# A change to a kernel

A Trainium2 kernel in raw Bass. Each change is traced through the code before it is run; then its result is given, and at the end why.

## The inputs

From the reference program:

~~~python
D_MODEL = 1024
BATCH = 1
SEQ = 2048
DEPTH = 1
D_MIX = D_MODEL
D_GLA = D_MIX // 2
D_CONV = D_MIX - D_GLA
GLA_HEADS = 4
GLA_DV = D_GLA // GLA_HEADS
GLA_DK = GLA_DV // 2
GLA_DQK = GLA_HEADS * GLA_DK
GLA_LOWRANK = 16
GATE_NORMALIZER = 16.0
CHUNK = 64
CONF_KERNEL = 31
CONF_GROUPS = 4
FFN_HIDDEN = 2816
FFN_KERNEL = 3
N_MOD = 6
EPS = 1e-6
SPLITS = (GLA_DQK, 2 * GLA_DQK, 2 * GLA_DQK + D_GLA, 2 * GLA_DQK + 2 * D_GLA,
          2 * GLA_DQK + 2 * D_GLA + GLA_LOWRANK)
IN_COLS = 2 * GLA_DQK + 2 * D_GLA + GLA_LOWRANK + 2 * D_CONV
kernel_name = "hymba_gla_conformer_convffn_adaln"
_drawn_inputs = setup_inputs
def setup_inputs(seed: int = 0) -> dict:
    key = jax.random.key(seed)
    ks = jax.random.split(key, 22)
    def nrm(k, shape, scale):
        return jax.random.normal(k, shape, jnp.float32) * scale
    F2 = 2 * FFN_HIDDEN
    return {
        "x": nrm(ks[0], (BATCH, SEQ, D_MODEL), 1.0),
        "c": nrm(ks[1], (BATCH, D_MODEL), 1.0),
        "ada_w": nrm(ks[2], (DEPTH, D_MODEL, N_MOD * D_MODEL), D_MODEL ** -0.5),
        "ada_b": nrm(ks[3], (DEPTH, N_MOD * D_MODEL), 0.02),
        "norm1_g": 1.0 + nrm(ks[4], (DEPTH, D_MODEL), 0.02),
        "w_in": nrm(ks[5], (DEPTH, D_MODEL, IN_COLS), D_MODEL ** -0.5),
        "w_alpha": nrm(ks[6], (DEPTH, GLA_LOWRANK, GLA_DQK), GLA_LOWRANK ** -0.5),
        "b_alpha": nrm(ks[7], (DEPTH, GLA_DQK), 0.1),
        "gla_norm_g": 1.0 + nrm(ks[8], (DEPTH, GLA_DV), 0.02),
        "conf_dw_w": nrm(ks[9], (DEPTH, CONF_KERNEL, D_CONV), CONF_KERNEL ** -0.5),
        "conf_dw_b": nrm(ks[10], (DEPTH, D_CONV), 0.02),
        "conf_gn_g": 1.0 + nrm(ks[11], (DEPTH, D_CONV), 0.02),
        "conf_gn_b": nrm(ks[12], (DEPTH, D_CONV), 0.02),
        "conf_pw_w": nrm(ks[13], (DEPTH, D_CONV, D_CONV), D_CONV ** -0.5),
        "conf_pw_b": nrm(ks[14], (DEPTH, D_CONV), 0.02),
        "w_out": nrm(ks[15], (DEPTH, D_MIX, D_MODEL), D_MIX ** -0.5),
        "norm2_g": 1.0 + nrm(ks[16], (DEPTH, D_MODEL), 0.02),
        "w_up": nrm(ks[17], (DEPTH, D_MODEL, F2), D_MODEL ** -0.5),
        "ffn_dw_w": nrm(ks[18], (DEPTH, FFN_KERNEL, F2), FFN_KERNEL ** -0.5),
        "ffn_dw_b": nrm(ks[19], (DEPTH, F2), 0.02),
        "w_down": nrm(ks[20], (DEPTH, FFN_HIDDEN, D_MODEL), FFN_HIDDEN ** -0.5),
        "final_g": 1.0 + nrm(ks[21], (D_MODEL,), 0.02),
    }
def setup_inputs(seed=0):
    import zlib
    import numpy as np
    out = dict(_drawn_inputs(seed))
    spreads = {}
    factors = {'norm1_g': 3.88,
     'gla_norm_g': 7.395,
     'conf_dw_b': 27.143,
     'conf_gn_g': 64.0,
     'conf_gn_b': 64.0,
     'conf_pw_b': 57.264,
     'norm2_g': 13.232,
     'ffn_dw_b': 14.087,
     'final_g': 7.694}
    for name, (base, spread) in spreads.items():
        noise = np.random.default_rng([zlib.crc32(name.encode()), seed]).standard_normal(out[name].shape)
        drawn = base * np.exp(spread * noise) if base else spread * noise
        out[name] = __import__('jax').numpy.asarray(drawn.astype(out[name].dtype))
    for name, factor in factors.items():
        out[name] = (out[name] * factor).astype(out[name].dtype)
    return out
~~~

## The kernel

This version passes the check below. Parts that the changes do not touch are left out, as marked.

~~~python
from contextlib import ExitStack
import concourse.bass as bass
from concourse import mybir
F32 = mybir.dt.float32
F32R = mybir.dt.float32r
U8 = mybir.dt.uint8
ALU = mybir.AluOpType
ACT = mybir.ActivationFunctionType
P = 128
SEQ, D = 2048, 1024
KD = D // P
HALF = 1024
NHALF = SEQ // HALF
TT = HALF // P
NB = HALF // 512
CHUNK = 64
NCH = HALF // CHUNK
HEADS, DK, DV = 4, 64, 128
LOWRANK = 16
# ... lines 20 to 33 left out
S_U = 1
S_QK = 9
S_V = 13
S_G = 17
S_PW = 21
S_OUT = 25
S_FFN = 33
NSLAB = S_FFN + 3 * HT
PER = dict(
    raw_in0=16 * NSLAB // 3, raw_in1=16 * NSLAB // 3, raw_in2=16 * NSLAB // 3,
# ... lines 44 to 50 stand in the diff
    v_tr=4, v_ready=4, qk_in=4,
    sc_zero=1, sckt_done=TT, sckt_read=TT, kv_done=TT, state_ready=2 * TT, o_done=TT,
    o_sq=8, o_scaled=8, o_ss=4, o_ln=2, o_rstd=4, o_gated=4,
    cent_done=4, cent_sq=4, cent_out=4, var_done=4, gn_ln=4, gn_rstd=4, gn_done=4, gn_silu=4, pwin_hi=4, pwin_lo=4,
# ... lines 55 to 61 left out
def build(nc, x, c, ada_w, ada_b, norm1_g, w_in, w_alpha, b_alpha, gla_norm_g, conf_dw_w, conf_dw_b,
          conf_gn_g, conf_gn_b, conf_pw_w, conf_pw_b, w_out, norm2_g, w_up, ffn_dw_w, ffn_dw_b, w_down,
          final_g, out):
    with ExitStack() as ctx:
        def sb(name, shape, dt=F32):
            return ctx.enter_context(nc.sbuf_tensor(name, shape, dt))
        sem = {n: ctx.enter_context(nc.semaphore(n)) for n in PER}
        once = {n: ctx.enter_context(nc.semaphore(n)) for n in (
            "vec_in", "ident_zero", "ident_ready", "mask_one", "mask_tri", "mask_ready", "ones_set", "center_ready",
            "consts_set", "vec_tr", "vec_ready", "c_in", "c_silu", "mod_acc", "mod_sum", "mod_ready", "scale_ready",
            "alpha_in", "ada_in0", "ada_in1", "ada_in2")}
        def at(name, h, k, passed=0):
            const = h * PER[name] + k + CREDIT.get(name, 0)
            return sem[name], passed + const if const else passed
        arena_at = -(-nc.sbuf_base // 32) * 32
        arena = sb("arena", [P, 15650])
        act_hi = sb("act_hi", [P, KD, HALF], F32R)
        act_lo = sb("act_lo", [P, KD, HALF], F32R)
        resid = sb("resid", [P, TT, D])
# ... lines 81 to 85 left out
        ones = sb("ones", [P, P])
# ... lines 87 to 91 left out
        mod = sb("mod", [P, 6 * KD])
        scale1 = sb("scale1", [P, KD])
        scale2 = sb("scale2", [P, KD])
        alpha = sb("alpha", [LOWRANK, 256])
        c_col = sb("c_col", [P, KD])
        stat = sb("stat", [P, 2 * TT])
# ... lines 98 to 102 left out
        c_act = sb("c_act", [P, KD])
        def view(at_, n):
            return arena[:, at_:at_ + n]
        q_in = view(0, 2048).rearrange("p (a t) -> p a t", a=2)
# ... lines 107 to 110 left out
        conv_buf = [view(10240 + i * USLOT, USLOT) for i in range(5)]
        scanmask = q_st[:, 2, :]
        a_lr = q_st[:, 0, :]
        cum = resid[:, 4:6, :]
        v_tok = resid[:, 0:4, :].rearrange("p a b -> p (a b)").rearrange("p (t c) -> p t c", t=TT)
        gate = resid[:, 4:8, :]
        def over(name, at_):
            return nc.alloc_sbuf_tensor_at(name, [P, 2, HALF], F32R, offset=arena_at + 4 * at_)
        pwin_hi = [over("pwin_hi0", 4096), over("pwin_hi1", 8192)]
        pwin_lo = [over("pwin_lo0", 6144), over("pwin_lo1", 0)]
        UB = 1026
        s_at = 4 * UB + 3072
        xhat = [view(t * D if t < 6 else s_at + 4096 + (t - 6) * D, D) for t in range(TT)]
        final_row = view(s_at + 4096 + 2048, D)
        u_buf = [[view((2 * b + i) * UB, UB) for i in range(2)] for b in range(2)]
        c_buf = [view(4 * UB + i * 1024, 1024) for i in range(2)]
        gt2_row = view(4 * UB + 2048, 1024)
# ... lines 128 to 137 left out
        ps = [ctx.enter_context(nc.psum_tensor(f"ps{i}", [P, 1024], F32)) for i in range(4)]
# ... lines 139 to 144 left out
        def slab_src(s):
            if s >= S_OUT:
                w, col = w_out2, (s - S_OUT) * P
            elif s >= S_PW:
                w, col = pw2, (s - S_PW) * P
            elif s >= S_QK:
                w, col = w_in2, (s - S_QK) * P
            elif s >= S_U:
                i = (s - S_U) // 2
                w, col = w_in2, (COL_UVAL if (s - S_U) % 2 else COL_UGATE) + i * P
# ... lines 155 to 159 left out
        ADA_N = 256
        ADA_1, ADA_ALL = 2 * D // ADA_N, 6 * D // ADA_N
        def ada_buf(n):
            if n < ADA_1:
                buf = view((6144, 8192, 13320)[n % 3], 2048)
            else:
                t = (0, 2, 6)[n % 3]
# ... lines 167 to 182 stand in the diff
        @block.sync
        def _(sp):
            sp.dma_start(c_col[:, :], c.rearrange("o (p k) -> (o p) k", p=P)).then_inc(once["c_in"], 16)
            ada_v = ada2.rearrange("(p k) n -> p k n", p=P)
            def load_ada(n):
                if n >= 3:
                    sp.wait_ge(once["mod_acc"], KD * (n - 2))
                sp.dma_start(ada_buf(n), ada_v[:, :, n * ADA_N:(n + 1) * ADA_N]).then_inc(once[f"ada_in{n % 3}"], 16)
            for n in range(3):
                load_ada(n)
            sp.dma_start(vec_rows(0)[0:8, :], rows(norm1_g)).then_inc(once["vec_in"], 16)
            sp.dma_start(vec_rows(0)[8:16, :], rows(norm2_g)).then_inc(once["vec_in"], 16)
            sp.dma_start(vec_rows(0)[16:64, :], rows(ada_b)).then_inc(once["vec_in"], 16)
            sp.dma_start(vec_rows(0)[64:65, :], gla_norm_g).then_inc(once["vec_in"], 16)
            sp.dma_start(vec_rows(0)[65:67, :], rows(b_alpha)).then_inc(once["vec_in"], 16)
            for n, v in enumerate((conf_dw_b, conf_gn_g, conf_gn_b, conf_pw_b)):
                sp.dma_start(vec_rows(0)[67 + 4 * n:71 + 4 * n, :], rows(v)).then_inc(once["vec_in"], 16)
            sp.dma_start(vec_rows(0)[83:127, :], rows(ffn_dw_b)).then_inc(once["vec_in"], 16)
            sp.dma_start(vec_rows(1)[0:124, :], conf_dw_w[0].rearrange("k (a p) -> (k a) p", p=P)).then_inc(once["vec_in"], 16)
            ffn_rows = ffn_dw_w[0].rearrange("k (a p) -> (k a) p", p=P)
            sp.dma_start(vec_rows(2)[0:88, :], ffn_rows[0:88, :]).then_inc(once["vec_in"], 16)
            sp.dma_start(vec_rows(3)[0:44, :], ffn_rows[88:132, :]).then_inc(once["vec_in"], 16)
            sp.dma_start(alpha[:, :], w_alpha[0]).then_inc(once["alpha_in"], 16)
            for n in range(3, ADA_1):
                load_ada(n)
            def load(h, s, slot, src, k=0, n=1024):
                sp.wait_ge(*at("split_done", h, s - 2, k))
                dst = raw[slot][:, 0:n]
                if len(src.shape) == 3:
                    dst = dst.rearrange("p (k n) -> p k n", n=P)
                sp.dma_start(dst, src).then_inc(sem[f"raw_in{slot}"], 16)
            up_v = w_up2.rearrange("(k p) n -> p k n", p=P)
            for h in range(NHALF):
                for s in range(S_FFN):
                    load(h, s, s % 3, slab_src(s), n=512 if S_PW <= s < S_OUT else 1024)
                    if h == 0 and 2 <= s < 10:
                        for i in range(2):
                            load_ada(ADA_1 + 2 * (s - 2) + i)
# ... lines 221 to 227 left out
                up(0, S_FFN, 0)
                with sp.Fori(0, NG // 2) as gg:
                    for b in range(2):
# ... lines 231 to 237 stand in the diff
        def _(pool):
            pool.sem_inc(sem["split_done"], CREDIT["split_done"])
            nc.gpsimd.memset(ident[:, :], 0.0).then_inc(once["ident_zero"], 1)
# ... lines 241 to 252 left out
            def split(h, s, k, kr, n=1024, down=None, downs=0):
                slot = s % 3
                pool.wait_ge(*at(f"raw_in{slot}", h, 16 * (s // 3 + 1), kr * 16))
                r = raw[slot][:, 0:n]
                if down is not None:
                    nc.gpsimd.tensor_tensor(r, r, gt2_row, ALU.mult).then_inc(sem["down_scaled"], 1)
                    pool.wait_ge(*at("down_scaled", h, down + 1, downs))
                pool.wait_ge(*at("slab_done", h, s - 2, k))
                pool.sem_inc(sem["slot_taken"], 1)
                nc.gpsimd.tensor_scalar(w_hi[slot][:, 0:n], r, 1.0, 0.0, ALU.mult, ALU.add).then_inc(sem["split_hi"], 1)
# ... lines 263 to 284 stand in the diff
                        s0 = S_FFN + 4 + 6 * b
                        for i in range(4):
                            split(h, s0 + i, gg * 12, gg * 4)
                        for i in range(4, 6):
                            split(h, s0 + i, gg * 12, gg * 4, down=2 * b + i - 4, downs=gg * 4)
                for i in range(2):
                    split(h, NSLAB - 2 + i, 0, 0, down=HT - 2 + i)
# ... lines 292 to 294 left out
        def _(pe):
            for n in ("slab_done", "y_tr", "down_done"):
                pe.sem_inc(sem[n], CREDIT[n])
            mm = nc.tensor.matmul
            pe.wait_ge(once["vec_in"], 13 * 16)
            pe.wait_ge(once["ident_ready"], 1)
            for n, r in enumerate((127, 124, 88, 44)):
                last = nc.tensor.transpose(ps[3][:, n * P:n * P + r], vec_rows(n)[0:r, :], ident[0:r, 0:r])
            last.then_inc(once["vec_tr"], 1)
            def mod_sum(first, last):
                for n in range(first, last):
# ... lines 306 to 312 stand in the diff
            def norm_transposes(h, w, blk):
# ... lines 314 to 320 stand in the diff
                    for t in range(4):
                        last = nc.tensor.transpose(dst[:, t * P:(t + 1) * P],
                                                   xhat[4 * blk + t][:, k * P:(k + 1) * P], ident[:, :])
                    last.then_inc(sem["norm_tr"], 1)
            def act_in(k):
                return act_hi[:, k, :], act_lo[:, k, :]
            def pw_in(k):
                return pwin_hi[k // 2][:, k % 2, :], pwin_lo[k // 2][:, k % 2, :]
            def project(dst, slot, K, src=act_in, ready=(), between=None):
                wh = w_hi[slot][:, :].rearrange("p (k n) -> p k n", n=P)
                wl = w_lo[slot][:, :].rearrange("p (k n) -> p k n", n=P)
                for nb in range(NB):
                    if nb and between is not None:
                        between()
                    cols = slice(nb * 512, nb * 512 + 512)
                    for k in range(K):
                        if (nb, k) in ready:
                            pe.wait_ge(*ready[nb, k])
                        hi, lo = src(k)
                        mm(dst[:, cols], wh[:, k, :], hi[:, cols], start=(k == 0), stop=False)
                        mm(dst[:, cols], wh[:, k, :], lo[:, cols], start=False, stop=False)
                        last = mm(dst[:, cols], wl[:, k, :], hi[:, cols], start=False, stop=(k == K - 1))
                last.then_inc(sem["slab_done"], 1)
            def slab(h, s, ready=(), between=None):
# ... lines 345 to 351 stand in the diff
                for t in range(TT):
                    last = nc.tensor.transpose(dst[:, t * P:(t + 1) * P], src[:, t * P:(t + 1) * P], ident[:, :])
                last.then_inc(sem[done], 1)
# ... lines 355 to 367 left out
            def scores(h, tt):
# ... lines 369 to 371 left out
                for head in range(HEADS):
                    hp, hd = head // 2, head % 2
                    d = slice(64 * hd, 64 * hd + 64)
                    mm(ps[2][:, hd * 512 + hp * P:hd * 512 + hp * P + P], k_in[d, hp, tok], q_in[d, hp, tok],
                       start=True, stop=True)
                for hp in range(2):
                    last = nc.tensor.transpose(ps[2][:, (2 + hp) * P:(3 + hp) * P], k_out[:, hp, tok], ident[:, :])
                last.then_inc(sem["sckt_done"], 1)
            def keys_values(h, tt):
# ... lines 381 to 383 left out
                for par in range(2):
                    t = slice(64 * par, 64 * par + 64)
                    for head in range(HEADS):
                        hp, hd = head // 2, head % 2
                        last = mm(ps[3][64 * hd:64 * hd + 64, par * 512 + hp * P:par * 512 + hp * P + P],
                                  k_out[t, hp, tt * P + 64 * hd:tt * P + 64 * hd + 64], v_tok[t, tt, head * DV:(head + 1) * DV],
                                  start=True, stop=True)
                last.then_inc(sem["kv_done"], 1)
            def outputs(h, tt):
# ... lines 393 to 395 left out
                for hp in range(2):
                    at_ = tt % 4 * 2 * P
                    dst = ps[hp][:, at_:at_ + 2 * P].rearrange("p (d q) -> p d q", d=2)
                    for hd in range(2):
                        head = 2 * hp + hd
                        mm(dst[:, hd, :], v_tok[:, tt, head * DV:(head + 1) * DV], sc_sb[tt % 2][:, hd, hp, :],
                           start=(hd == 0), stop=False)
                    for ch in (2 * tt, 2 * tt + 1):
                        st = state0 if ch == 0 else state[:, ch % 4]
                        last = mm(dst[:, :, ch % 2 * CHUNK:(ch % 2 + 1) * CHUNK], st[:, hp, :],
                                  q_st[:, 2 * hp:2 * hp + 2, ch * CHUNK:(ch + 1) * CHUNK], start=False, stop=(ch % 2 == 1))
                last.then_inc(sem["o_done"], 1)
            def over_partitions(dst, weights, src, done):
                for nb in range(NB):
                    cols = slice(nb * 512, nb * 512 + 512)
                    last = mm(dst[:, cols], weights[:, :], src[:, cols], start=True, stop=True)
                last.then_inc(sem[done], 1)
# ... lines 413 to 421 left out
            def variance(h, i):
                pe.wait_ge(*at("cent_sq", h, i + 1))
                if i < 2:
                    pe.wait_ge(*at("cent_out", h, i + 1))
                else:
                    pe.wait_ge(*at("o_scaled", h, 8))
                over_partitions(ps[i % 2 + (2 if i < 2 else 0)], ones, t_buf[i % 2], "var_done")
            def o_squares(h, head):
# ... lines 430 to 434 left out
                over_partitions(ps[2 + head % 2], ones, (q_in if head < 2 else k_in)[:, head % 2, :], "o_ss")
            def normed_ready(h, w):
                return {(nb, k): at("h_lo", h, w * 16 + 8 * nb + k + 1) for nb in range(NB) for k in range(KD)}
            def up(h, s, k, ht, b, ready=(), between=None):
                for i in range(2):
                    pe.wait_ge(*at("split_done", h, s + i + 1, k))
                    pe.wait_ge(*at("pfree0" if i else "pfree1", h, (17 if i else 16) + b, ht))
                    project(ps[0 if i else 1], (s + i) % 3, KD, ready=() if i else ready,
                            between=None if i else between)
            def down(h, s, k, par, g, g0):
                pe.wait_ge(*at("split_done", h, s + 2, k))
                pe.wait_ge(*at("s_lo", h, 2 * g0 + 2, g * 2))
                for tt in range(TT):
                    pe.wait_ge(*at("down_added", h, g0 * TT + tt - 1, g * TT))
                    tok = slice(tt * P, (tt + 1) * P)
                    for nb in range(2):
                        dst = ps[2 + tt % 2][:, nb * 512:(nb + 1) * 512]
                        cols = slice(nb * 512, (nb + 1) * 512)
                        for b in range(2):
                            wh, wl = w_hi[(s + b) % 3], w_lo[(s + b) % 3]
                            mm(dst, s_hi[par][:, b, tok], wh[:, cols], start=(b == 0), stop=False)
                            mm(dst, s_hi[par][:, b, tok], wl[:, cols], start=False, stop=False)
                            last = mm(dst, s_lo[par][:, b, tok], wh[:, cols], start=False, stop=(b == 1))
                            if (tt, nb, b) == (TT - 1, 1, 0):
                                last.then_inc(sem["slab_done"], 1)
                    last.then_inc(sem["down_done"], 1)
                pe.wait_ge(*at("down_done", h, g0 * TT + TT, g * TT))
                pe.sem_inc(sem["slab_done"], 1)
            for h in range(NHALF):
# ... lines 464 to 466 left out
                slab(h, S_A, ready=normed_ready(h, 0), between=lambda: norm_transposes(h, 0, 1))
                slab(h, S_U)
                pe.wait_ge(once["alpha_in"], 16)
                pe.wait_ge(*at("pfree0", h, 1))
                for a in range(2):
                    for nb in range(NB):
                        cols = slice(nb * 512, nb * 512 + 512)
                        last = mm(ps[2 + a][:, cols], alpha[:, a * P:(a + 1) * P], a_lr[0:LOWRANK, cols],
                                  start=True, stop=True)
# ... lines 476 to 484 stand in the diff
                        centered(h, 0)
                        centered(h, 1)
                    if s == S_G + 2:
                        variance(h, 0)
                        variance(h, 1)
                pe.wait_ge(*at("qk_in", h, 4))
                pe.wait_ge(*at("v_ready", h, 4))
                pe.wait_ge(*at(pf(S_PW - 1)[0], h, pf(S_PW - 1)[1] + 1))
                pe.wait_ge(*at(pf(S_PW - 2)[0], h, pf(S_PW - 2)[1] + 1))
                pe.wait_ge(*at("gn_ln", h, 2))
# ... lines 495 to 498 left out
                        scores(h, tt + 1)
                    outputs(h, tt)
# ... lines 501 to 511 stand in the diff
                slab(h, S_PW + 2)
                slab(h, S_PW + 3)
                pe.wait_ge(*at("o_lo", h, 4))
                for s in range(S_OUT, S_FFN):
                    slab(h, s, ready={(0, 4): at("pwout_lo", h, 3), (0, 7): at("pwout_lo", h, 4)} if s == S_OUT else ())
# ... lines 517 to 520 left out
                up(h, S_FFN, 0, 0, 0, ready=normed_ready(h, 1), between=lambda: norm_transposes(h, 1, 1))
                pe.wait_ge(*at("gt2_diag", h, 1))
                pe.wait_ge(*at("hs_ready", h, 32))
                for nb in range(2):
                    last = mm(ps[3][:, nb * 512:nb * 512 + 512], ones[:, :], gt2_row[:, nb * 512:nb * 512 + 512],
                              start=True, stop=True)
                last.then_inc(sem["gt2_tr"], 1)
                up(h, S_FFN + 2, 0, 0, 1)
                pe.wait_ge(*at("gt2_ready", h, 1))
                with pe.Fori(0, NG // 2) as gg:
                    for p in range(2):
                        for b in range(2):
                            up(h, S_FFN + 4 + 6 * p + 2 * b, gg * 12, gg * 4, 2 * p + 2 + b)
                        down(h, S_FFN + 8 + 6 * p, gg * 12, p, gg * 2, p)
                down(h, NSLAB - 2, 0, (NG - 1) % 2, 0, NG - 1)
        @block.scalar
# ... lines 537 to 551 stand in the diff
            A(fw[:, 0:88], ps[3][:, 2 * P:2 * P + 88], ACT.Copy)
            A(fw[:, 88:132], ps[3][:, 3 * P:3 * P + 44], ACT.Copy).then_inc(once["vec_ready"], 1)
            act.wait_ge(once["vec_ready"], 1)
            act.wait_ge(once["consts_set"], 1)
            def squares(h, w, tiles):
                for t in tiles:
                    n = w * TT + t
                    if n:
                        act.wait_ge(*at("sumsq", h, n))
                    if w == 0 and t % 2 == 0:
                        act.wait_ge(*at(f"x_in{t // 2}", h, 16))
                    dst = (junk, t_buf[1][:, 0:EARLY], t_buf[0][:, 0:D - EARLY])[w]
                    src = (xhat[t], resid[:, t, 0:EARLY], resid[:, t, EARLY:D])[w]
                    A(dst, src, ACT.Square, accum_out=stat[:, w // 2 * TT + t:w // 2 * TT + t + 1]).then_inc(sem["sumsq"], 1)
            def rstd(h, n, cols, source):
                act.wait_ge(*source)
                lo, hi = cols
                A(stat[:, TT + lo:TT + hi], stat[:, lo:hi], ACT.Ln, bias=eps_col[:, 0:1], scale=1.0 / D).then_inc(sem["ln_done"], 1)
                act.wait_ge(*at("ln_done", h, n))
# ... lines 571 to 576 stand in the diff
                for b in range(2):
                    for t in range(4 * b, 4 * b + 4):
                        act.wait_ge(*at("down_added", h, (NG - 1) * TT + t + 1))
                        if t:
                            act.wait_ge(*at("final_sq", h, t))
                        A(junk, resid[:, t, :], ACT.Square, accum_out=fstat[:, t:t + 1]).then_inc(sem["final_sq"], 1)
# ... lines 583 to 594 left out
            def free(s, ins):
                ins.then_inc(sem[pf(s)[0]], 1)
            def sigmoid(h, i):
                s = S_U + 2 * i
# ... lines 599 to 602 left out
            for h in range(NHALF):
                if h == 0:
                    x_rstd(0)
                act.wait_ge(once["scale_ready"], 1)
                act.wait_ge(once["mask_ready"], 1)
# ... lines 608 to 614 stand in the diff
                    A(q_in[:, a, :], ps[2 + a][:, :], ACT.Abs, bias=b)
                    ins = A(k_in[:, a, :], ps[2 + a][:, :], ACT.Identity, bias=b)
                ins.then_inc(sem["z_read"], 1)
# ... lines 618 to 627 left out
                A(k_out, k_out, ACT.Exp, scale=1.0 / GATE)
                cum_c = cum.rearrange("p a (c t) -> p a c t", t=CHUNK)
                A(decay[:, :, :], cum_c[:, :, :, CHUNK - 1], ACT.Exp, scale=1.0 / GATE)\
# ... lines 631 to 637 stand in the diff
                    A(v_tok[:, :, i * DV:(i + 1) * DV], ps[2 + i % 2][:, :].rearrange("p (t c) -> p t c", t=TT),
                      ACT.Copy).then_inc(sem["v_ready"], 1)
                act.wait_ge(*at("u_split", h, 8))
# ... lines 641 to 657 left out
                def gn_rstd(first):
                    for i in (first, first + 1):
                        act.wait_ge(*at("var_done", h, i + 1))
                        A(t_buf[i % 2], ps[i % 2 + (2 if i < 2 else 0)][:, :], ACT.Ln, bias=eps_col[:, 0:1])\
                            .then_inc(sem["gn_ln"], 1)
                    for i in (first, first + 1):
                        act.wait_ge(*at("gn_ln", h, i + 1))
# ... lines 665 to 684 left out
                def o_rstd(first):
                    for head in (first, first + 1):
                        act.wait_ge(*at("o_ss", h, head + 1))
                        ins = A(ps[2 + head % 2][:, :], ps[2 + head % 2][:, :], ACT.Ln, bias=eps_col[:, 0:1])
                    ins.then_inc(sem["o_ln"], 1)
                    act.wait_ge(*at("o_ln", h, first // 2 + 1))
                    for head in (first, first + 1):
# ... lines 692 to 714 left out
                for m in range(KD):
# ... lines 716 to 718 left out
                    if m == KD - 1:
                        act.wait_ge(*at("sumsq", h, 2 * TT))
                    free(s, A(t_buf[m % 2], ps[s % 2][:, :], ACT.Copy, scale=mod[:, 16 + m:17 + m]))
                    if m == KD - 2:
                        act.wait_ge(*at("y_added", h, EARLY // P))
                        squares(h, 1, range(TT))
                act.wait_ge(*at("y_added", h, KD))
                squares(h, 2, range(TT))
                rstd(h, 3, (0, TT), at("sum_all", h, 1))
                modulate(h, 1, scale2, 24)
                def conv_in(s, k, ht, b):
                    for i in range(2):
# ... lines 731 to 734 left out
                        u, src = u_buf[b % 2][i], ps[0 if i else 1]
                        A(u[:, 0:2], ffn_halo[:, bass.ds(n, 1), :].rearrange("p a t -> p (a t)"), ACT.Copy).then_inc(sem["u_in"], 1)
                        act.wait_ge(*at("u_in", h, 2 * b + i + 1, ht * 2))
                        A(u[:, 2:UB], src[:, :], ACT.Copy)
                        A(ffn_halo[:, bass.ds(n, 1), :].rearrange("p a t -> p (a t)"), src[:, HALF - 2:HALF], ACT.Copy)
                        A(c_buf[i], src[:, :], ACT.Identity, scale=fw[:, bass.ds(n + 4 * HT, 1)],
# ... lines 741 to 743 left out
                conv_in(S_FFN, 0, 0, 0)
                act.wait_ge(*at("gt2_tr", h, 1))
                A(gt2_row, ps[3][:, :], ACT.Copy).then_inc(sem["gt2_ready"], 1)
                conv_in(S_FFN + 2, 0, 0, 1)
                with act.Fori(0, NG // 2) as gg:
                    for p in range(2):
                        for b in range(2):
                            conv_in(S_FFN + 4 + 6 * p + 2 * b, gg * 12, gg * 4, 2 * p + 2 + b)
                act.wait_ge(*at("s_lo", h, HT))
                act.wait_ge(*at("down_done", h, (NG - 1) * TT))
                if h < NHALF - 1:
                    load_x(h + 1)
                act.dma_start(final_row, final_g.partition_broadcast(P)).then_inc(sem["fg_in"], 16)
                if h < NHALF - 1:
# ... lines 758 to 761 left out
        def _(dve):
            V = nc.vector
            for n in ("h_lo", "conv_ready", "down_added", "y_added", "pwout_lo"):
                dve.sem_inc(sem[n], CREDIT[n])
            V.memset(ones[:, :], 1.0 / P).then_inc(once["ones_set"], 1)
# ... lines 767 to 769 left out
            V.memset(eps_col[:, :], EPS).then_inc(once["consts_set"], 1)
            dve.wait_ge(once["ident_ready"], 1)
            dve.wait_ge(once["ones_set"], 1)
# ... lines 773 to 798 stand in the diff
            def split(h, hi, lo, src, name, n, passed=0):
                V.tensor_copy(hi, src).then_inc(sem[name + "_hi"], 1)
                dve.wait_ge(*at(name + "_hi", h, n, passed))
                V.tensor_tensor(lo, src, hi.bitcast(F32), ALU.subtract).then_inc(sem[name + "_lo"], 1)
            def split_norm(h, w):
                for j in range(16):
                    blk, k = j // 8, j % 8
                    cols = slice(blk * 512, blk * 512 + 512)
                    dve.wait_ge(*at("hs_ready", h, w * 16 + j + 1))
                    split(h, act_hi[:, k, cols], act_lo[:, k, cols], hs[j % 2], "h", w * 16 + j + 1)
            def mod_ready(first, src, scale, col, gain):
                n = src.shape[1]
                V.scalar_tensor_tensor(mod[:, first:first + n], src, float(P), vecs[:, V_ADAB + first:V_ADAB + first + n],
                                       ALU.mult, ALU.add)\
                    .then_inc(once["mod_ready"], 1)
                dve.wait_ge(once["mod_ready"], 2 if first else 1)
                V.scalar_tensor_tensor(scale[:, :], mod[:, col:col + 8], 1.0, vecs[:, gain:gain + 8], ALU.add, ALU.mult)\
                    .then_inc(once["scale_ready"], 1)
            dve.wait_ge(once["c_silu"], 1)
            mod_acc(0, ADA_1)
            for h in range(NHALF):
                if h == 0:
                    for t in range(4):
                        normed(0, 0, t)
# ... lines 823 to 828 stand in the diff
                    mod_acc(ADA_1, ADA_1 + 2)
                V.memset(scanmask, 1.0).then_inc(sem["mask_set"], 1)
                dve.wait_ge(*at("mask_set", h, 1))
                V.memset(scanmask[:, 0:HALF:CHUNK], 0.0).then_inc(sem["mask_set"], 1)
                dve.wait_ge(*at("slab_done", h, S_A + 1))
                V.tensor_copy(a_lr[0:LOWRANK, :], ps[0][0:LOWRANK, :]).then_inc(sem["pfree0"], 1)
# ... lines 835 to 841 stand in the diff
                dve.wait_ge(*at("log_decay", h, 1))
                if h:
                    dve.wait_ge(*at("cum_stored", h, 0))
                for a in range(2):
                    ins = V.tensor_tensor_scan(cum[:, a, :], scanmask, k_in[:, a, :], 0.0, ALU.mult, ALU.add)
                ins.then_inc(sem["cum_ready"], 1)
# ... lines 848 to 861 left out
                def glu(i):
                    s = S_U + 2 * i + 1
                    buf = conv_buf[i + 1]
                    V.tensor_copy(buf[:, 0:HALO], conv_halo[:, i, :])
                    dve.wait_ge(*at("slab_done", h, s + 1))
                    dve.wait_ge(*at(pf(s - 1)[0], h, pf(s - 1)[1] + 1))
                    V.tensor_tensor(buf[:, HALO:HALO + HALF], ps[s % 2][:, :], t_buf[i % 2], ALU.mult)\
# ... lines 869 to 871 left out
                    V.tensor_copy(conv_halo[:, i, :], buf[:, HALF:HALF + HALO]).then_inc(sem["u_split"], 1)
                BEFORE_GLA = 4 * TAPS - 21
                def taps(first, last):
                    for n in range(first, last):
                        i, k = n // TAPS, n % TAPS
                        dst = conv_buf[i][:, 0:HALF]
                        src = conv_buf[i + 1][:, k:k + HALF]
                        w = cw[:, 4 * k + i:4 * k + i + 1]
                        if k == 0:
                            dve.wait_ge(*at("u_split", h, 2 * i + 2))
                            ins = V.tensor_scalar(dst, src, w, vecs[:, V_CB + i:V_CB + i + 1], ALU.mult, ALU.add)
                        else:
                            ins = V.scalar_tensor_tensor(dst, src, w, dst, ALU.mult, ALU.add)
                        ins.then_inc(sem["conv_tap"], 1)
                        dve.wait_ge(*at("conv_tap", h, n + 1))
                def queries(a):
                    s = S_QK + a
                    dve.wait_ge(*at("slab_done", h, s + 1))
                    q = ps[s % 2]
                    V.scalar_tensor_tensor(q_in[:, a, :], q[:, :], DK ** -0.5, q_in[:, a, :], ALU.mult, ALU.mult)
                    for hd in range(2):
                        d = slice(64 * hd, 64 * hd + 64)
                        ins = V.scalar_tensor_tensor(q_st[d, 2 * a + hd, :], q[d, :], DK ** -0.5, cum[d, a, :],
                                                     ALU.mult, ALU.mult)
                    ins.then_inc(sem["qk_in"], 1)
                    dve.wait_ge(*at("qk_in", h, a + 1))
                    dve.sem_inc(sem[pf(s)[0]], 1)
                def keys(a):
                    s = S_QK + 2 + a
                    dve.wait_ge(*at("slab_done", h, s + 1))
                    V.tensor_tensor(k_in[:, a, :], ps[s % 2][:, :], k_in[:, a, :], ALU.mult)
# ... lines 903 to 913 stand in the diff
                taps(cut[3], cut[4])
                if h == 0:
                    dve.wait_ge(once["mod_sum"], ADA_ALL)
                    mod_ready(2 * ADA_1, ps[3][:, 0:2 * (ADA_ALL - ADA_1)], scale2, 32, V_G2)
# ... lines 918 to 920 left out
                taps(cut[4], cut[5])
                queries(1)
                taps(cut[5], cut[6])
                keys(0)
                taps(cut[6], cut[7])
# ... lines 926 to 929 left out
                def gn_scale(i):
                    dve.wait_ge(*at("cent_out", h, i + 1))
                    dve.wait_ge(*at("gn_rstd", h, i + 1))
                    V.tensor_tensor(conv_buf[i][:, 0:HALF], conv_buf[i][:, 0:HALF], t_buf[i % 2], ALU.mult)\
                        .then_inc(sem["gn_done"], 1)
                taps(cut[7], 89)
# ... lines 936 to 947 left out
                def update_state(tt):
                    dve.wait_ge(*at("kv_done", h, tt + 1))
                    dve.wait_ge(*at("o_done", h, tt))
                    for par in range(2):
# ... lines 952 to 954 left out
                        for hp in range(2):
                            ins = V.scalar_tensor_tensor(new[:, hp, :], old[:, hp, :], decay[:, hp, ch:ch + 1],
                                                         ps[3][:, par * 512 + hp * P:par * 512 + hp * P + P],
                                                         ALU.mult, ALU.add)
                        ins.then_inc(sem["state_ready"], 1)
                        dve.wait_ge(*at("state_ready", h, ch + 1))
                def scale_o(j):
                    dve.wait_ge(*at("o_sq", h, 2 * j + 2))
                    for hp in range(2):
                        for hd in range(2):
                            g = gate[:, 2 * hp + hd, j * 2 * P:(j + 1) * 2 * P].rearrange("p (t q) -> p t q", t=2)
                            ins = V.scalar_tensor_tensor(g, o_bank(hp, j)[:, hd], vecs[:, V_GLAG:V_GLAG + 1], g,
                                                         ALU.mult, ALU.mult)
                        ins.then_inc(sem["o_scaled"], 1)
# ... lines 969 to 985 left out
                def split_pwin(i):
                    dve.wait_ge(*at("gn_silu", h, i + 1))
                    split(h, pwin_hi[i // 2][:, i % 2, :], pwin_lo[i // 2][:, i % 2, :], conv_buf[i][:, 0:HALF],
# ... lines 989 to 998 left out
                def gate_o(head):
                    dve.wait_ge(*at("o_rstd", h, head + 1))
                    V.tensor_tensor(gate[:, head, :], ps[2 + head % 2][:, :], gate[:, head, :], ALU.mult)\
                        .then_inc(sem["o_gated"], 1)
                def split_o(head):
                    dve.wait_ge(*at("o_gated", h, head + 1))
                    split(h, act_hi[:, head, :], act_lo[:, head, :], gate[:, head, :], "o", head + 1)
                def split_pwout(i):
                    dve.wait_ge(*at(pf(S_PW + i)[0], h, pf(S_PW + i)[1] + 1))
                    split(h, act_hi[:, 4 + i, :], act_lo[:, 4 + i, :], t_buf[i % 2], "pwout", i + 1)
# ... lines 1009 to 1020 left out
                for m in range(KD):
                    ins = V.tensor_scalar(gt2_row[:, m * P:(m + 1) * P], ident[:, :], mod[:, 40 + m:41 + m], float(P),
                                          ALU.mult, ALU.mult)
                ins.then_inc(sem["gt2_diag"], 1)
                dve.wait_ge(*at("x_again", h, 64))
                for m in range(KD):
                    dve.wait_ge(*at("y_tr", h, m + 1))
                    col = resid[:, :, m * P:(m + 1) * P]
                    V.tensor_tensor(col, ps[2 + m % 2][:, :].rearrange("p (t c) -> p t c", t=TT), col, ALU.add)\
# ... lines 1030 to 1036 stand in the diff
                def add_down(g, g0, first=0, last=TT):
                    for tt in range(first, last):
                        dve.wait_ge(*at("down_done", h, g0 * TT + tt + 1, g * TT))
                        V.tensor_tensor(resid[:, tt, :], ps[2 + tt % 2][:, :], resid[:, tt, :], ALU.add)\
                            .then_inc(sem["down_added"], 1)
                def hidden(ht, b, g, g0, adds=False):
                    for i in range(2):
# ... lines 1044 to 1048 left out
                        V.scalar_tensor_tensor(c_buf[i], u[:, 1:1 + HALF], fw[:, bass.ds(n + 2 * HT, 1)], c_buf[i],
                                               ALU.mult, ALU.add).then_inc(sem["conv_half"], 1)
                        dve.wait_ge(*at("conv_half", h, 2 * b + i + 1, ht * 2))
                        V.scalar_tensor_tensor(c_buf[i], u[:, 0:HALF], fw[:, bass.ds(n, 1)], c_buf[i],
                                               ALU.mult, ALU.add).then_inc(sem["conv_ready"], 1)
# ... lines 1054 to 1057 left out
                    V.tensor_tensor(c_buf[1], c_buf[0], c_buf[1], ALU.mult).then_inc(sem["s_prod"], 1)
# ... lines 1059 to 1064 left out
                    split(h, s_hi[par][:, bb, :], s_lo[par][:, bb, :], c_buf[1], "s", b + 1, ht)
# ... lines 1066 to 1071 left out
                        for b in range(2):
                            hidden(gg * 4, 2 * p + 2 + b, gg * 2, p + 1, adds=(b == 1))
                for tt in range(TT):
# ... lines 1075 to 1082 stand in the diff
def kernel(**inputs):
    import numpy as _np
    import concourse.bacc as _bacc
# ... lines 1086 to 1097 left out
~~~

## The check

Each version is built for the chip and then run in the instruction-level simulator with its race detector on. The run must end, and the outputs must be finite and agree with the reference within bounds. A version can fail by a data race, a semaphore race, a deadlock, NaN or inf, wrong values, a read of memory that it has not written, or a refusal by the build. The simulator fills memory that was never written with NaN and refuses most reads of bytes that still belong to an earlier tile.

## Change 1, to the kernel above

~~~diff
--- before.py
+++ after.py
@@ -44,7 +44,7 @@
     slot_taken=NSLAB, split_hi=NSLAB, split_done=NSLAB, down_scaled=HT, slab_done=NSLAB,
     pfree0=17 + HT, pfree1=16 + HT,
     x_in0=16, x_in1=16, x_in2=16, x_in3=16, x_again=64, fg_in=16, out_stored=16 * (TT - 2), cum_stored=16 * 2,
-    sumsq=3 * TT, sum_all=1, ln_done=3, rstd_ready=3, xh_ready=TT, xh_pool=TT,
+    sumsq=3 * TT, sum_all=1, ln_done=3, rstd_ready=3, xh_ready=2 * TT,
     final_sq=TT, final_ln=2, final_rstd=2, norm_tr=32, hs_ready=32, h_hi=32, h_lo=32,
     z_done=1, z_read=1, z_exp=1, zl_ready=1, mask_set=2, log_decay=1, cum_ready=1, ref_ready=1, ref_exp=1,
     last_ready=1, decay_ready=1, exps_ready=1, u_split=8, conv_tap=4 * TAPS,
@@ -167,16 +167,15 @@
                 buf = resid[:, t:t + 2, :].rearrange("p a b -> p (a b)")
             return buf.rearrange("p (k n) -> p k n", k=KD)
         def acc_buf(n):
-            if n < ADA_1:
-                at_ = 10240 + n % 4 * ADA_N
-            else:
-                at_ = (7168, 9216)[n % 8 // 4] + n % 4 * ADA_N
-            return view(at_, ADA_N)
+            at_ = 10240 + n % 2 * 2 * ADA_N if n < ADA_1 else (7168, 9216)[n % 4 // 2] + n % 2 * 2 * ADA_N
+            return view(at_, 2 * ADA_N).rearrange("p (a n) -> p a n", a=2)
+        SUM_AFTER = (S_U + 2, S_U + 5, S_U + 7, S_QK)
         EARLY = 6 * P
         def final_order(h):
             return (4, 5, 6, 7, 0, 1, 2, 3) if h < NHALF - 1 else tuple(range(TT))
-        def store(eng, h):
-            for n, t in enumerate(final_order(h)):
+        def store(eng, h, first, last):
+            for n in range(first, last):
+                t = final_order(h)[n]
                 eng.wait_ge(*at("final_done", h, n + 1))
                 eng.dma_start(out[0].rearrange("(a p) d -> p a d", p=P)[:, h * TT + t:h * TT + t + 1, :],
                               resid[:, t:t + 1, :]).then_inc(sem["cum_stored" if t in (4, 5) else "out_stored"], 16)
@@ -231,7 +230,7 @@
                         up(gg * 2 + (b + 1), S_FFN + 4 + 6 * b, gg * 12)
                         down(gg * 2 + b, S_FFN + 8 + 6 * b, gg * 12)
                 down(NG - 1, NSLAB - 2, 0)
-            store(sp, NHALF - 1)
+            store(sp, NHALF - 1, 0, TT)
             sp.wait_ge(sem["out_stored"], NHALF * PER["out_stored"])
             sp.wait_ge(sem["cum_stored"], NHALF * PER["cum_stored"])
         @block.gpsimd
@@ -263,22 +262,14 @@
                 pool.wait_ge(*at("split_hi", h, s + 1, k))
                 nc.gpsimd.tensor_tensor(w_lo[slot][:, 0:n], r, w_hi[slot][:, 0:n].bitcast(F32), ALU.subtract)\
                     .then_inc(sem["split_done"], 1)
-            def normed(h, w):
-                pool.wait_ge(*at("rstd_ready", h, 3 if w else 2))
-                for t in range(4, TT):
-                    nc.gpsimd.tensor_scalar(xhat[t], resid[:, t, :] if w else xhat[t], stat[:, TT + t:TT + t + 1], None,
-                                            ALU.mult).then_inc(sem["xh_pool"], 1)
             for h in range(NHALF):
-                normed(h, 0)
                 with pool.Fori(0, S_PW // 3) as j:
                     for i in range(3):
                         split(h, i, j * 3, j)
                 for s in range(S_PW, S_FFN):
                     split(h, s, 0, 0, n=512 if s < S_OUT else 1024)
-                for s in range(S_FFN, S_FFN + 3):
+                for s in range(S_FFN, S_FFN + 4):
                     split(h, s, 0, 0)
-                normed(h, 1)
-                split(h, S_FFN + 3, 0, 0)
                 pool.wait_ge(*at("gt2_ready", h, 1))
                 with pool.Fori(0, NG // 2) as gg:
                     for b in range(2):
@@ -306,7 +297,9 @@
                     pe.wait_ge(once["mod_acc"], KD * (n + 1))
                     for m in range(2):
                         dst, j = (ps[0], 2 * n + m) if n < ADA_1 else (ps[3], 2 * (n - ADA_1) + m)
-                        ins = mm(dst[:, j:j + 1], acc_buf(n)[:, m * P:(m + 1) * P], ones[:, 0:1], start=True, stop=True)
+                        for a in range(2):
+                            ins = mm(dst[:, j:j + 1], acc_buf(n)[:, a, m * P:(m + 1) * P], ones[:, 0:1],
+                                     start=(a == 0), stop=(a == 1))
                     ins.then_inc(once["mod_sum"], 1)
             pe.wait_ge(once["ones_set"], 1)
             mod_sum(0, ADA_1)
@@ -314,7 +307,7 @@
                 for j in range(8 * blk, 8 * blk + 8):
                     k = j % 8
                     if k == 0:
-                        pe.wait_ge(*at("xh_pool" if blk else "xh_ready", h, w * 4 + 4))
+                        pe.wait_ge(*at("xh_ready", h, w * TT + 4 * blk + 4))
                     if j >= 4:
                         pe.wait_ge(*at("hs_ready", h, w * 16 + j - 3))
                     dst = ps[2 + j % 4 // 2][:, j % 2 * 512:j % 2 * 512 + 512]
@@ -345,7 +338,7 @@
                 pe.wait_ge(*at("split_done", h, s + 1))
                 pe.wait_ge(*at(pf(s)[0], h, pf(s)[1]))
                 if S_PW <= s < S_OUT:
-                    project(ps[s % 2], s % 3, 4, src=pw_in)
+                    project(ps[s % 2], s % 3, 4, src=pw_in, ready=ready)
                 else:
                     project(ps[s % 2], s % 3, KD, ready=ready, between=between)
             def turn(src, dst, done):
@@ -476,9 +469,10 @@
                 last.then_inc(sem["z_done"], 1)
                 for s in range(S_U + 1, S_PW):
                     slab(h, s)
-                    if h == 0 and s in (S_U + 4, S_QK):
+                    if h == 0 and s in SUM_AFTER:
                         pe.wait_ge(*at("z_read", h, 1))
-                        mod_sum(*((ADA_1, ADA_1 + 8) if s < S_QK else (ADA_1 + 8, ADA_ALL)))
+                        first = ADA_1 + 4 * SUM_AFTER.index(s)
+                        mod_sum(first, first + 4)
                     if S_V < s <= S_V + 4:
                         turn_v(h, s - S_V - 1)
                     if s == S_G + 1:
@@ -501,11 +495,10 @@
                 centered(h, 2)
                 centered(h, 3)
                 variance(h, 2)
+                variance(h, 3)
                 o_squares(h, 0)
-                variance(h, 3)
                 o_squares(h, 1)
-                pe.wait_ge(*at("pwin_lo", h, 4))
-                slab(h, S_PW)
+                slab(h, S_PW, ready={(0, k): at("pwin_lo", h, k + 1) for k in range(4)})
                 slab(h, S_PW + 1)
                 o_squares(h, 2)
                 o_squares(h, 3)
@@ -537,15 +530,15 @@
         def _(act):
             A = nc.scalar.activation
             x_t = x[0].rearrange("(a p) d -> p a d", p=P)
-            def load_x(h):
-                for n in range(4):
+            def load_x(h, pieces=range(4)):
+                for n in pieces:
                     if h == 0:
-                        act.wait_ge(once[f"ada_in{n % 3}"], 16 * (n // 3 + 1))
+                        act.wait_ge(once["mod_acc"], KD * (n + 1))
                     dst = view(2 * n * D if n < 3 else s_at + 4096, 2 * D).rearrange("p (a d) -> p a d", a=2)
                     act.dma_start(dst, x_t[:, h * TT + 2 * n:h * TT + 2 * n + 2, :]).then_inc(sem[f"x_in{n}"], 16)
             act.wait_ge(once["c_in"], 16)
             A(c_act[:, :], c_col[:, :], ACT.Silu).then_inc(once["c_silu"], 1)
-            load_x(0)
+            load_x(0, (0, 1))
             act.wait_ge(once["vec_tr"], 1)
             A(vecs[:, :], ps[3][:, 0:127], ACT.Copy)
             A(cw[:, :], ps[3][:, P:P + 124], ACT.Copy)
@@ -571,6 +564,8 @@
                 A(stat[:, TT + lo:TT + hi], stat[:, TT + lo:TT + hi], ACT.Exp, scale=-0.5).then_inc(sem["rstd_ready"], 1)
             def x_rstd(h):
                 for b in range(2):
+                    if h == 0 and b:
+                        load_x(0, (2, 3))
                     squares(h, 0, range(4 * b, 4 * b + 4))
                     rstd(h, b + 1, (4 * b, 4 * b + 4), at("sumsq", h, 4 * b + 4))
             def final_rstd(h):
@@ -608,7 +603,7 @@
                 modulate(h, 0, scale1, 0)
                 if h:
                     final_rstd(h - 1)
-                    store(act, h - 1)
+                    store(act, h - 1, 0, 2)
                 act.wait_ge(*at("z_done", h, 1))
                 for a in range(2):
                     b = vecs[:, V_BA + a:V_BA + a + 1]
@@ -631,7 +626,11 @@
                     .then_inc(sem["decay_ready"], 1)
                 act.wait_ge(*at("decay_ready", h, 1))
                 A(cum, cum, ACT.Exp, scale=1.0 / GATE).then_inc(sem["exps_ready"], 1)
+                if h:
+                    store(act, h - 1, 2, 5)
                 sigmoid(h, 2)
+                if h:
+                    store(act, h - 1, 5, TT)
                 sigmoid(h, 3)
                 def v_ready(i):
                     act.wait_ge(*at("v_tr", h, i + 1))
@@ -773,26 +772,27 @@
             V.tensor_tensor(center[:, :], ident[:, :], ones[:, :], ALU.subtract).then_inc(once["center_ready"], 1)
             def mod_acc(first, last):
                 for n in range(first, last):
-                    if 4 <= n < ADA_1:
+                    if 2 <= n < ADA_1:
+                        dve.wait_ge(once["mod_sum"], n - 1)
+                    elif n >= ADA_1 + 4:
                         dve.wait_ge(once["mod_sum"], n - 3)
-                    elif n >= ADA_1 + 8:
-                        dve.wait_ge(once["mod_sum"], n - 7)
                     dve.wait_ge(once[f"ada_in{n % 3}"], 16 * (n // 3 + 1))
                     buf, acc = ada_buf(n), acc_buf(n)
                     for k in range(KD):
-                        if k == 0:
-                            ins = V.tensor_scalar(acc, buf[:, k, :], c_act[:, k:k + 1], None, ALU.mult)
+                        if k < 2:
+                            ins = V.tensor_scalar(acc[:, k, :], buf[:, k, :], c_act[:, k:k + 1], None, ALU.mult)
                         else:
-                            dve.wait_ge(once["mod_acc"], KD * n + k)
-                            ins = V.scalar_tensor_tensor(acc, buf[:, k, :], c_act[:, k:k + 1], acc, ALU.mult, ALU.add)
+                            dve.wait_ge(once["mod_acc"], KD * n + k - 1)
+                            ins = V.scalar_tensor_tensor(acc[:, k % 2, :], buf[:, k, :], c_act[:, k:k + 1],
+                                                         acc[:, k % 2, :], ALU.mult, ALU.add)
                         ins.then_inc(once["mod_acc"], 1)
             def normed(h, w, t):
-                dve.wait_ge(*at("rstd_ready", h, 3 if w else 1))
+                dve.wait_ge(*at("rstd_ready", h, 3 if w else t // 4 + 1))
                 V.tensor_scalar(xhat[t], resid[:, t, :] if w else xhat[t], stat[:, TT + t:TT + t + 1], None, ALU.mult)\
                     .then_inc(sem["xh_ready"], 1)
-            def final_scale(h, tiles):
+            def final_scale(h, first, last):
                 dve.wait_ge(*at("fg_in", h, 16))
-                for t in tiles:
+                for t in final_order(h)[first:last]:
                     dve.wait_ge(*at("final_rstd", h, t // 4 + 1))
                     V.scalar_tensor_tensor(resid[:, t, :], resid[:, t, :], fstat[:, TT + t:TT + t + 1], final_row,
                                            ALU.mult, ALU.mult).then_inc(sem["final_done"], 1)
@@ -823,6 +823,8 @@
                     dve.wait_ge(once["vec_ready"], 1)
                     dve.wait_ge(once["mod_sum"], ADA_1)
                     mod_ready(0, ps[0][:, 0:2 * ADA_1], scale1, 8, V_G1)
+                    for t in range(4, TT):
+                        normed(0, 0, t)
                     dve.wait_ge(once["mask_ready"], 1)
                 split_norm(h, 0)
                 if h == 0:
@@ -835,7 +837,7 @@
                 if h == 0:
                     mod_acc(ADA_1 + 2, ADA_1 + 4)
                 else:
-                    final_scale(h - 1, final_order(h - 1))
+                    final_scale(h - 1, 0, 2)
                 dve.wait_ge(*at("mask_set", h, 2))
                 dve.wait_ge(*at("zl_ready", h, 1))
                 V.scalar_tensor_tensor(k_in, k_in, 0.0, q_in, ALU.min, ALU.subtract).then_inc(sem["log_decay"], 1)
@@ -903,11 +905,13 @@
                     V.tensor_tensor(k_out[:, a, :], ps[s % 2][:, :], k_out[:, a, :], ALU.mult).then_inc(sem["qk_in"], 1)
                     dve.wait_ge(*at("qk_in", h, a + 3))
                     dve.sem_inc(sem[pf(s)[0]], 1)
-                cut = (0, 8, 18, 26, 26, 30, 36, 42) if h == 0 else (0, 10, 25, 40, 46, 51, 57, 63)
+                cut = (0, 9, 20, 29, 29, 33, 39, 45) if h == 0 else (0, 10, 21, 36, 42, 47, 53, 59)
                 for i in range(4):
                     glu(i)
                     if h == 0:
                         mod_acc(ADA_1 + (4, 6, 8, 12)[i], ADA_1 + (6, 8, 12, 16)[i])
+                    elif i < 2:
+                        final_scale(h - 1, (2, 5)[i], (5, 8)[i])
                     if i < 3:
                         taps(cut[i], cut[i + 1])
                 dve.wait_ge(*at("exps_ready", h, 1))
@@ -1030,7 +1034,7 @@
                         .then_inc(sem["y_added"], 1)
                 dve.wait_ge(*at("sumsq", h, 3 * TT))
                 V.tensor_tensor(stat[:, 0:TT], stat[:, 0:TT], stat[:, TT:2 * TT], ALU.add).then_inc(sem["sum_all"], 1)
-                for t in range(4):
+                for t in range(TT):
                     normed(h, 1, t)
                 dve.wait_ge(*at("slab_done", h, S_FFN))
                 split_norm(h, 1)
@@ -1075,8 +1079,11 @@
                     add_down(0, NG - 1, tt, tt + 1)
                     if h < NHALF - 1 and 3 <= tt < 7:
                         normed(h + 1, 0, tt - 3)
-                if h == NHALF - 1:
-                    final_scale(h, final_order(h))
+                if h < NHALF - 1:
+                    for t in range(4, TT):
+                        normed(h + 1, 0, t)
+                else:
+                    final_scale(h, 0, TT)
 _INS = ["x", "c", "ada_w", "ada_b", "norm1_g", "w_in", "w_alpha", "b_alpha", "gla_norm_g", "conf_dw_w", "conf_dw_b",
         "conf_gn_g", "conf_gn_b", "conf_pw_w", "conf_pw_b", "w_out", "norm2_g", "w_up", "ffn_dw_w", "ffn_dw_b",
         "w_down", "final_g"]
~~~

### Trace

1. The hunks, in order.
 - `PER`: `xh_ready=2*TT`, `xh_pool` dropped.
 - `acc_buf`: two rows of 256 per tile; adds `SUM_AFTER`; `store` takes a range.
 - `sp`: the last `store` call covers 0..TT.
 - `pool`: `normed` removed, `split` of `S_FFN+3` joins the loop.
 - `mod_sum`: two accumulating matmuls per column.
 - `norm_transposes`: waits on `xh_ready` alone.
 - `slab`/`project`: `ready` passed on for `S_PW`.
 - PE sums in four groups; `variance(3)` moved before `o_squares(0)`; the `pwin_lo` 4 wait becomes per-k waits.
 - `load_x`: in pieces, paced by `mod_acc`.
 - `act`: stores of the previous half as (0,2), (2,5), (5,8).
 - `mod_acc`: two chains. `normed` handles all tiles on DVE. `final_scale` takes ranges.
 - DVE: new `cut`; `final_scale(h - 1, (2, 5)[i], (5, 8)[i])` after `glu(i)`.

2. Counts of `xh_ready`. For h=0: 4 before `mod_ready`, 4 after, 8 for w=1, total 16. For h=1: 4 during the last `add_down`, 4 after it, 8 for w=1, total 16. The waits are `w*8 + 4*blk + 4`: 4, 8, 12, 16. Matches `PER`. `normed` waits for `rstd_ready` `t // 4 + 1`, and `x_rstd` supplies 1 and 2. Closed.

3. `acc_buf` reuse. For n<8 the slots are 10240 and 10752, each 512 wide. Tile 2 waits for `mod_sum` 1 (tile 0 summed) and tile 7 for 6 (tile 5). For n>=8 the slots are 7168, 7680, 9216, 9728; tile 12 waits for 9 (tile 8 summed), tile 23 for 20 (tile 19). Within a tile, k=2 waits for 8n+1, so op 0 is complete; k=7 waits for 8n+6, so op 5, which wrote row 1, is complete. Closed.

4. PSUM of `mod_sum`. Column j gets `start` on a=0 and accumulates on a=1, back to back. The next `start` clears the bits of the bank and not its data, as the Trainium skill's PSUM page states, and finished columns are not accumulated on again. Closed.

5. Deadlock through the four sum groups? s = 3, 6, 8, 9 need tiles up to 11, 15, 19, 23.
 - Tiles 10 and 11 come before `log_decay`; 12 and 13 after `glu(0)` (slab 2); 14 and 15 after `glu(1)` (slab 4); 16..19 after `glu(2)` (slab 6); 20..23 after `glu(3)` (slab 8). Each slab is issued before the sum that needs it.
 - Tile 16 waits for `mod_sum` 13, given at s=6; tile 20 waits for 17, given at s=8.
 - On `sp`, `load_ada(22)` at s=9 waits for tile 19 and `load_ada(23)` for tile 20, whose data were loaded at s=8 and whose slab 8 is already loaded.
 No cycle.

6. `load_x(0, (0, 1))` waits for `mod_acc` 8 and 16. Of `act`, DVE's tiles 0 and 1 need only `c_silu`, which was raised before it. Pieces 2 and 3 wait for 24 and 32; those need PE sums, which do not wait on `act`. Piece 3 lands at 11272..13320, clear of the acc slots (to 11264) and of the third ada buffer (from 13320). Closed.

7. Stores and scales at h=1. `final_order(0)` is 4,5,6,7,0,1,2,3. `final_scale(0,0,2)` scales tiles 4 and 5; `act` stores them, and the scan waits for `cum_stored` 32. Then DVE does tiles 6,7,0 after `glu(0)` and tiles 1,2,3 after `glu(1)`. `act` stores 2..5 before `sigmoid(2)` and 5..8 before `sigmoid(3)`, and neither `glu(0)` nor `glu(1)` needs those sigmoids. Counts close. Whether the `v_tok` write waits for `out_stored` lies in lines left out.

8. Does `final_row` still hold the gains when those later scales run? `final_row = view(s_at + 4096 + 2048, D)` with `s_at = 4*1026 + 3072 = 7176`, so it covers columns 13320..14344 of the arena. It was loaded at the end of h=0 and, in the printed lines, is not reloaded until the end of h=1.
 `conv_buf[i]` is `view(10240 + i * USLOT, USLOT)`. `USLOT` is left out, but five slots must fit in 15650, so USLOT <= 1082; and a slot holds HALO+HALF, where 31 taps read `k:k + HALF` with k up to 30, so at least 1054.
 `glu(0)` writes `conv_buf[1]`: it starts at 11294..11322 and ends by 12404. That misses `final_row`, so tiles 6, 7, 0 scale correctly.
 `glu(1)` writes `conv_buf[2]`: it starts at 12348..12404, and its 1054 columns end at 13402..13458. That end lies above 13320. So `buf[:, HALO:HALO + HALF]` overwrites the first 82 to 138 columns of `final_row`.

9. Order of the two on DVE at i=1: the loop calls `glu(i)` first and then, under `elif i < 2`, `final_scale(h - 1, 5, 8)`. The scale of tiles 1, 2, 3 multiplies `resid` by `final_row`, whose first columns are now gated convolution input. Old code ran the whole of `final_scale(h - 1, ...)` before any `glu`, so it never met this.
 The `fg_in` wait is long satisfied and does not restore the row. In `glu`, the copy `conv_halo[:, i, :]` reads the columns the product wrote, and the product carries an increment; lines 869 to 871 between them are left out, so whether a wait completes the product before the scale is not visible. With a wait the result is finite and wrong; without one it is an unordered read as well.

10. Size of the error: the gains are about 7.7 (`final_g` factor 7.694), while the replacement is a product of a value and a sigmoid, of either sign and varying per token. Rows 128..511 in at least 82 columns of the output are wrong far beyond rounding. No NaN arises, since the bytes are written and finite.

11. Remaining places. `pwin_lo` per k: k needs `pwin_lo` k+1, which covers hi and lo of that k. Slab `S_PW` (21) writes `ps[1]`, which held `variance(3)`, read by `act`'s Ln of i=3. The former wait for 4 splits implied that read; now `pwin_lo` 1 does so if `gn_silu` 1 follows `gn_ln` 4 on `act`, or `pf(S_PW)` may cover it. Those lines are left out, so this stays a possible race and not a finding. The move of `variance(3)` changes `ps[1]` against `ps[2]`, separate banks. `pool`'s `split` of `S_FFN+3` waits for `slab_done` of `S_FFN+1`, which the first `up` supplies before `gt2_ready`. Closed.

12. Weighing: counts and reuse close in steps 2 to 7. Step 8's overwrite is fixed by arena offsets and by DVE program order, so it happens on every schedule in h=1. The PSUM doubt of step 11 comes earlier in time but rests on unseen lines. The forecast is a run that ends with finite, wrong values in tiles 1 to 3 of the first half, with a race as the second possibility.

Verdict before the run: it gives wrong values (chance of passing: 5 in 100).

### Result

The version failed with a data race.

~~~text
PsumBankConflict: PSUM bank conflict (core 0): PE WRITE(ps1) and the earlier Activation READ(ps1) both use PSUM bank 2, partitions 0-31, and nothing orders them: the earlier instruction is Activation instruction #84 and engine PE is only synchronized with Activation instructions through #82.
Prior Instruction I-7739 : ACT Activation wait:S[var_done]>=4 out=[dt.float32@tmp_set+1024:[[2048, 128], [1, 1024]]] in=[dt.float32@ps1_set:[[1024, 128], [1, 1024]], dt.float32@eps_col_set:[[1, 128], [1, 1]], 1, 0] func=ActivationFunctionType.Ln  update:S[gn_ln]++1
Current Instruction I-2694 :  PE Matmult wait:S[pwin_lo]>=1 out=[dt.float32@ps1_set:[[1024, 128], [1, 512]]] in=[dt.float32r@pwin_hi0_49_set:[[2048, 128], [1, 512]], dt.float32r@w_hi0_set:[[1024, 128], [1, 128]]] start_tensor_calc=True stop_tensor_calc=False tile_size=(128, 128) tile_position=(0, 0) 
~~~

## Trying a fix

Step 11 names this: `var_done` 4 marks the Ln of `ps1`, Activation #84; `pwin_lo` 1 orders PE only through #82. PE must wait for `gn_ln` 4 before `S_PW`. Step 8's overwrite of `final_row` stands too; finishing those scales after `glu(0)` cures it.

~~~diff
--- before.py
+++ after.py
@@ -499,4 +499,5 @@
                 o_squares(h, 0)
                 o_squares(h, 1)
+                pe.wait_ge(*at("gn_ln", h, 4))
                 slab(h, S_PW, ready={(0, k): at("pwin_lo", h, k + 1) for k in range(4)})
                 slab(h, S_PW + 1)
@@ -911,6 +912,6 @@
                     if h == 0:
                         mod_acc(ADA_1 + (4, 6, 8, 12)[i], ADA_1 + (6, 8, 12, 16)[i])
-                    elif i < 2:
-                        final_scale(h - 1, (2, 5)[i], (5, 8)[i])
+                    elif i == 0:
+                        final_scale(h - 1, 2, TT)
                     if i < 3:
                         taps(cut[i], cut[i + 1])
~~~

`gn_ln` reaches 4 once both remaining Ln reads end, so `ps[1]` and `ps[0]` are free, while the waits per k stay. The variances precede the new wait, so no cycle appears. All old tiles are scaled before `glu(1)`, with `conv_tap` waits between, and `final_done` still counts 8. The risk is the second half, which the run did not reach: waits on `out_stored` lie in left-out lines and may not suit the later stores. Chance of passing: 70 in 100.

The patched version passed the check.

The run confirms that the patched version passes, both halves included. The wait on `gn_ln` 4 cures the PSUM fault and keeps the waits per `k`. The second edit gives up the last split of the scales: six tiles now follow `glu(0)`. No run tested either edit alone, so the overwrite of `final_row` rests on arithmetic. The feared mismatch with the left-out `out_stored` waits did not show.

## Why change 1 failed

The deciding rule is the one on the Trainium skill's PSUM page: accesses by two engines to one bank and quadrant need an order between them. Before the change, the wait for `pwin_lo` 4 gave it, since the fourth split follows the fourth group's normalisation and so its Ln. A chip is exposed too. Where the accesses overlap, that page gives `PSUM_COLLISION` and mostly wrong data for the reader. No chip run is shown.

The trace in hindsight. Step 11 reached the pair but left it a "possible race and not a finding", and step 12 ranked it below the `final_row` overwrite. It left open that `pf(S_PW)` or the order on `act` might cover the read.

The printed code spoke against both. `slab` waits for `pf(s)[1]` without the `+ 1`, likely the release of `S_PW - 2`, which PE already awaits before the scores, ahead of `variance(h, 3)`. `gn_rstd(first)` works in pairs on two `t_buf` slots, so group 0's normalisation likely finishes without the second pair; the place of its `gn_silu` is in lines left out, and the message settles that the first split does not imply the last Ln. PE's explicit `gn_ln` 2 wait, after the first two variances in `ps[2]` and `ps[3]`, showed what guard a variance bank needs.

Step 8's arithmetic recounts: the writes of `glu(1)` to `conv_buf[2]` reach at least column 13402, past the start of `final_row` at 13320. The failing run did not test that second fault, because the check stopped in the first half. The patched version does not have it: `final_scale(h - 1, 2, TT)` now follows `glu(0)`, before `glu(1)` writes there.

To carry over. When one wait for the last of several pieces is split into per-piece waits, list every access that the old wait also ordered, PSUM reads included, and check that some wait ahead of the reuse of those bytes or that bank still implies each one.
